# A change to a kernel

A Trainium2 kernel in raw Bass. Each change is traced through the code before it is run; then its result is given, and at the end why.

## The inputs

From the reference program:

~~~python
D_MODEL = 2048
BATCH = 1
SEQ = 1024
DEPTH = 1
CHUNK = 64
HEAD_DIM = 64
N_HEADS = 16
N_KV_HEADS = 2
GROUP = N_HEADS // N_KV_HEADS
ATTN_WIDTH = N_HEADS * HEAD_DIM
KV_WIDTH = N_KV_HEADS * HEAD_DIM
WINDOW = 128
WINDOW_CHUNKS = WINDOW // CHUNK
BAND = WINDOW_CHUNKS * CHUNK
N_BUCKETS = 32
MAX_DISTANCE = 128
CONV_WIDTH = D_MODEL // 2
CONV_K = 3
D_MIX = ATTN_WIDTH + CONV_WIDTH
SPLIT_SIZES = (ATTN_WIDTH, KV_WIDTH, KV_WIDTH, ATTN_WIDTH,
               CONV_WIDTH, CONV_WIDTH, CONV_WIDTH, CONV_WIDTH)
SPLIT_POINTS = tuple(int(s) for s in np.cumsum(SPLIT_SIZES)[:-1])
IN_COLS = int(sum(SPLIT_SIZES))
EPS = 1e-6
NEG = -1e30
kernel_name = "hymba_swa_sink_shortconv_t5bias"
_drawn_inputs = setup_inputs
def setup_inputs(seed: int = 0) -> dict:
    key = jax.random.key(seed)
    ks = jax.random.split(key, 9)
    f32 = jnp.float32
    x = jax.random.normal(ks[0], (BATCH, SEQ, D_MODEL), f32)
    norm_w = 1.0 + 0.02 * jax.random.normal(ks[1], (DEPTH, D_MODEL), f32)
    w_in = jax.random.normal(ks[2], (DEPTH, D_MODEL, IN_COLS), f32) * D_MODEL ** -0.5
    sinks = jax.random.normal(ks[3], (DEPTH, N_HEADS), f32)
    conv_w = jax.random.normal(ks[4], (DEPTH, CONV_K, CONV_WIDTH), f32) * CONV_K ** -0.5
    conv_b = 0.01 * jax.random.normal(ks[5], (DEPTH, CONV_WIDTH), f32)
    w_out = jax.random.normal(ks[6], (DEPTH, D_MIX, D_MODEL), f32) * D_MIX ** -0.5
    rel_bias = 0.5 * jax.random.normal(ks[7], (N_BUCKETS, N_HEADS), f32)
    final_norm_w = 1.0 + 0.02 * jax.random.normal(ks[8], (D_MODEL,), f32)
    return {"x": x, "norm_w": norm_w, "w_in": w_in, "sinks": sinks,
            "conv_w": conv_w, "conv_b": conv_b, "w_out": w_out,
            "rel_bias": rel_bias, "final_norm_w": final_norm_w}
def setup_inputs(seed=0):
    import zlib
    import numpy as np
    out = dict(_drawn_inputs(seed))
    spreads = {}
    factors = {'norm_w': 3.449, 'sinks': 64.0, 'conv_b': 61.587, 'final_norm_w': 8.186, 'rel_bias': 5.706}
    for name, (base, spread) in spreads.items():
        noise = np.random.default_rng([zlib.crc32(name.encode()), seed]).standard_normal(out[name].shape)
        drawn = base * np.exp(spread * noise) if base else spread * noise
        out[name] = __import__('jax').numpy.asarray(drawn.astype(out[name].dtype))
    for name, factor in factors.items():
        out[name] = (out[name] * factor).astype(out[name].dtype)
    return out
~~~

## The kernel

This version passes the check below. Parts that the changes do not touch are left out, as marked.

~~~python
import math
from contextlib import ExitStack
import numpy as np
import concourse.bass as bass
from concourse import mybir
F32 = mybir.dt.float32
F32R = mybir.dt.float32r
ALU = mybir.AluOpType
ACT = mybir.ActivationFunctionType
AX_X = mybir.AxisListType.X
P = 128
D = 2048
# ... lines 13 to 29 left out
N = 512
ST = S // P
KT = D // P
HK = KT // 2
QP = HK // 2
# ... lines 35 to 41 left out
GATES, QKV, CONV0, OUT0, OUT1 = 0, 1, 2, 6, 7
BLOCKS = 8
ORDER = [(2, 1, 3, 6, 7, 5, 4)] + [(2, 1, 6, 7, 5, 3, 4)] * 5 + [(1, 2, 3, 6, 7, 5, 4), (2, 1, 6, 7, 5, 3, 4)]
AT = [{p: i for i, p in enumerate(o)} for o in ORDER]
ON_CHIP = (GATES, OUT0)
# ... lines 47 to 49 left out
LEN = 7 * QP
STEPS = BLOCKS * LEN
# ... lines 52 to 58 left out
def at(b, p, q=0):
    return b * LEN + AT[b][p] * QP + q
def place(n):
    return n // LEN, ORDER[n // LEN][n % LEN // QP], n % QP
# ... lines 63 to 66 left out
def tiles_done(b, p, t):
    return sum(7 * (w - 1) for w in WIDE[:b]) + AT[b][p] * (WIDE[b] - 1) + t + 1
BANK, BANK_BEFORE = {}, {}
def _banks():
    held, free, loose = {}, [0, 1, 2, 3, 4, 5], []
    for b in range(BLOCKS):
# ... lines 73 to 78 left out
        for p in ORDER[b]:
            if (b, p) == (GATES, 3):
# ... lines 81 to 109 left out
def _slots():
    holder, loads, stores = {}, {}, {}
    for n in range(STEPS):
# ... lines 113 to 147 left out
def build(nc, x, norm_w, w_in, sinks, conv_w, conv_b, w_out, rel_bias, final_norm_w, one_hot, out):
    ctx = ExitStack()
    with ctx:
        def sem(name):
            return ctx.enter_context(nc.semaphore(name))
        def sb(name, shape, offset, dt=F32):
            return nc.alloc_sbuf_tensor_at(name, shape, dt, offset=16512 + offset)[(slice(None),) * len(shape)]
# ... lines 155 to 161 left out
        raw = sb("raw", [P, 2, KT, N], 0)
# ... lines 163 to 183 left out
        xw = sb("xw", [P, 2, 2, HK, P], Z + 32 * KB, F32R)
# ... lines 185 to 203 left out
        y_back = [z[:, 0, 0:HK, :].rearrange("p (t a) c -> p t (a c)", t=4),
                  z[:, 0, HK:, :].rearrange("p (t a) c -> p t (a c)", t=4)]
# ... lines 206 to 236 left out
        s1_ready = sem("s1_ready")
        s2_ready = sem("s2_ready")
        s3_ready = sem("s3_ready")
        s4_ready = sem("s4_ready")
# ... lines 241 to 245 left out
        w_lo_ready = sem("w_lo_ready")
# ... lines 247 to 335 left out
        def wait_raw(engine, b, c, q):
            parts = sum(2 if CONV0 <= i < OUT0 else 1 for i in range(b + 1))
            engine.wait_ge(raw_loaded[8 * c + q], 16 * parts)
        block = ctx.enter_context(nc.Block())
        @block.sync
        def _(sp):
            def load_raw(b, c, j):
                k = slice(2 * j, 2 * j + 2)
                if b > 0:
                    p = {(0, 0): 7, (0, 1): 3, (1, 0): 5, (1, 1): 4}[c, j // QP]
                    sp.wait_ge(w_lo_ready, at(b - 1, p, j % QP) + 1)
                if b == GATES:
# ... lines 348 to 350 left out
                elif b < OUT0:
                    m = b - CONV0
                    for r in range(2):
                        op = sp.dma_start(raw[:, c, k, r * 2 * P:(r + 1) * 2 * P],
# ... lines 355 to 361 left out
                sp.dma_start(raw[:, c, k, :], src).then_inc(raw_loaded[8 * c + j], 16)
            def load_more(c, h):
                if (c, h) == (0, 0):
                    sp.wait_ge(x_lo_ready, x_index(at(GATES, 7, QP - 1), 1) + 1)
                sp.dma_start(x_raw[:, c, h * HK:(h + 1) * HK, :],
                             w_in_v[:, h * HK:(h + 1) * HK, K_ROW + c * P:K_ROW + (c + 1) * P]
                             ).then_inc(more_loaded[2 * c + h], 16)
            def load_x(n):
                b, p, q = place(n)
                made = GATES if b < OUT0 else OUT0
# ... lines 372 to 375 left out
                if x_pair(n) > 1 and n - (made + 1) * LEN < 2:
                    sp.wait_ge(x_lo_ready, x_index(at(made, 6, QP - 1), 1) + 1)
                    sp.wait_ge(t3_ready, QP * (1 if made == GATES else 2))
                    sp.wait_ge(t4_ready, QP * (1 if made == GATES else 2))
                for i in range(2):
                    k, turn = S_TURN[at(made, p, q), i]
# ... lines 382 to 384 left out
                sp.dma_start(to.rearrange("p i a c -> p (i a c)").bitcast(F32),
                             x_park[0 if made == GATES else 1, at(made, p, q) % LEN].rearrange("p i c -> p (i c)")
# ... lines 387 to 427 left out
            def load_qk(u):
# ... lines 429 to 431 left out
                for c in range(2):
                    half = slice(c * HEAD, (c + 1) * HEAD)
# ... lines 434 to 457 left out
            def load_mix(h, j):
                k = slice(2 * j, 2 * j + 2)
                sp.wait_ge(o_stored, 16 * UNITS)
                if j >= QP:
                    sp.wait_ge(conv_stored[h], 16 * (j - QP + 1))
                if (h, j // QP) == (1, 0):
                    sp.wait_ge(conv_step, conv_count(OUT0 - 1, 20))
                if (h, j // QP) == (1, 1):
# ... lines 466 to 505 left out
            for j in (4, 5, 6, 7, 0, 1):
                load_raw(GATES, 0, j)
            for n in range(-3, STEPS):
                if n + 3 < STEPS and (n + 3) // LEN not in ON_CHIP and n + 3 >= LEN:
# ... lines 510 to 519 left out
                b, p, q = place(n)
                i = AT[b][p]
                if b == GATES and n < 2:
                    load_x_tile(6 + n)
                    load_raw(GATES, 0, 2 + n)
                if b == GATES and 2 <= n < 6:
                    load_raw(GATES, 1, n - 2)
                    load_raw(GATES, 1, QP + n - 2)
                for quarter in range(4):
# ... lines 529 to 539 left out
                    if b == GATES:
# ... lines 541 to 561 left out
                    elif b < OUT0:
                        if b == CONV0 and (i, q, quarter) == (0, 1, 0):
                            store_qkv(3, 1, 0)
                            load_bias()
                            load_qk(0)
                            load_v(0)
                        if b > CONV0 and (i, q, quarter) == (0, 0, 2):
                            store_conv(b - 1, 1)
                        if b > CONV0 and (i, q, quarter) == (0, 2, 2):
                            store_conv(b - 1, 0)
                        if b == OUT0 - 1 and quarter == 2:
                            if i == 5:
                                load_mix(0, q)
                            if i == 6 and q < 3:
                                load_mix(0, QP + q)
                    elif b == OUT0:
                        if (i, q, quarter) == (0, 0, 2):
                            store_conv(b - 1, 1)
                        if (i, q, quarter) == (0, 2, 2):
                            store_conv(b - 1, 0)
                            for j in range(4, 7):
                                load_mix(1, j)
                            load_mix(0, 7)
                        if (i, q, quarter) == (0, 3, 2):
                            load_mix(1, 7)
                            for j in range(4):
                                load_mix(1, j)
                        if (i, q, quarter) == (3, 0, 0):
                            store_y(0, 0, 0)
                        if (i, q, quarter) == (6, 3, 2):
                            store_y(1, 1, 1)
                    elif b == OUT1:
                        if (i, q, quarter) == (0, 0, 3):
                            store_y(2, 0, 1)
                        if (i, q, quarter) == (0, 3, 0):
                            store_y(3, 1, 0)
                        if (i, q, quarter) == (1, 0, 0):
                            load_final_row()
                            load_back(0)
                            load_back(1)
                if n + 2 < STEPS:
                    b, p, q = place(n + 2)
                    if b + 1 < BLOCKS:
                        if p == 3:
                            load_raw(b + 1, 0, QP + q)
                        elif p == 7:
                            load_raw(b + 1, 0, q)
                        elif p == 5:
                            load_raw(b + 1, 1, q)
                        elif p == 4:
                            load_raw(b + 1, 1, QP + q)
                for l in (2 * n + 3, 2 * n + 4):
                    if 0 <= l < 2 * STEPS and l // (2 * LEN) in ON_CHIP and (l >= 3):
                        store_x(l // 2, l % 2)
            for h in (1, 0):
                for t in range(4):
                    store_out(h, t)
            sp.wait_ge(out_stored, 16 * 3 * ST)
        @block.gpsimd
        def _(pool):
            pool.memset(ident[:, :], 0.0).then_inc(ident_zero, 1)
            pool.memset(minus_half, -0.5).then_inc(minus_half_ready, 1)
            pool.wait_ge(ident_zero, 1)
            pool.affine_select(out=ident[:, :], in_=ident[:, :], compare_op=ALU.not_equal, fill=1.0, base=0,
                               pattern=[[-1, P]], channel_multiplier=1).then_inc(ident_ready, 1)
            pool.wait_ge(minus_half_ready, 1)
# ... lines 628 to 651 stand in the diff
                pool.wait_ge(more_loaded[2], 16)
                pool.wait_ge(more_loaded[3], 16)
                pool.tensor_tensor(a21, a21, a22, ALU.add).then_inc(more_s_ready, 1)
            def more_s2():
                pool.wait_ge(more_lo_ready, AT[QKV][1] + 1)
                pool.wait_ge(more_s_ready, 1)
                pool.tensor_tensor(a11, a21, a11, ALU.subtract).then_inc(more_s_ready, 1)
            def more_s4():
                pool.wait_ge(more_lo_ready, AT[QKV][2] + 1)
                pool.wait_ge(more_s_ready, 2)
                pool.tensor_tensor(a12, a12, a11, ALU.subtract).then_inc(more_s_ready, 1)
            def more_s3():
                pool.wait_ge(more_lo_ready, AT[QKV][6] + 1)
                pool.wait_ge(more_s_ready, 3)
                pool.tensor_tensor(a11, a22, a11, ALU.subtract).then_inc(more_s_ready, 1)
            def add_resid(b, i):
                c, h = ((0, 0), (1, 1), (0, 1), (1, 0))[i]
                if i == 0:
                    pool.wait_ge(sum_ready, sum_count(b, ORDER[b][1], 3))
                elif i == 3:
                    pool.wait_ge(copy_ready, copy_count(b, 7, 3))
                    pool.wait_ge(sum_ready, sum_count(b, 5, 3))
                else:
                    pool.wait_ge(sum_ready, sum_count(b, 3 if i == 2 and b == OUT1 else 5, 3))
                d0 = ((b - OUT0) * 2 + c) * N
                pool.dma_start(e[:, i, :, :], x_v[:, h * 4:h * 4 + 4, d0:d0 + N], accum_op=ALU.add
                               ).then_inc(resid_added[i], 16)
            def weight_y(t):
                pool.wait_ge(final_row_loaded, 16)
                pool.wait_ge(y_back_loaded[0], 16)
                pool.tensor_tensor(y_back[0][:, t, :], y_back[0][:, t, :], final_row[:, 0:2 * N], ALU.mult
                                   ).then_inc(y_weighted, 1)
                pool.wait_ge(y_squared, 16 + t + 1)
                pool.tensor_tensor(e[:, 0, t, :], e[:, 0, t, :], final_row[:, 2 * N:3 * N], ALU.mult
                                   ).then_inc(y_weighted, 1)
            def y_inv_std(i):
                tile = (4 + i) % 8
                pool.wait_ge(y_var_ready, i + 1)
                pool.tensor_tensor(y_rstd[:, tile:tile + 1], y_var[:, tile:tile + 1], minus_half, ALU.pow
                                   ).then_inc(y_rstd_ready, 1)
            for t in range(4):
                x_inv_std(t)
# ... lines 694 to 719 stand in the diff
                    elif (i, q) == (1, 3):
                        more_s2()
                    elif (i, q) == (2, 0):
                        more_s4()
                    elif (i, q) == (3, 1):
                        more_s3()
                if n < OUT0 * LEN:
                    continue
                b, p, q = place(n)
                i = AT[b][p]
                if (i, q) == (2, 0):
                    add_resid(b, 0)
                if b == OUT0:
                    if (i, q) == (6, 0):
                        for j in (1, 2, 3):
                            add_resid(b, j)
                else:
                    if (i, q) == (5, 0):
                        add_resid(b, 3)
                        add_resid(b, 1)
                        for t in range(4):
                            weight_y(t)
                    if (i, q) == (6, 0):
                        add_resid(b, 2)
            for i in range(ST):
                y_inv_std(i)
        @block.scalar
        def _(act):
            def w_hi(n):
                b, p, q = place(n)
                c, h = W_HOME[p]
# ... lines 751 to 763 stand in the diff
                act.activation(w_ring[:, n % NW, :, 0, :], raw[:, c, k:k + 2, :], ACT.Copy).then_inc(w_hi_ready, 1)
            def x_hi(n, i):
                b, p, q = place(n)
                h, k = X_HOME[p]
                kt16 = k * HK + 2 * q + i
                made = 0 if b == GATES else 1
                if p in (1, 2, 3):
                    if b == GATES:
                        act.wait_ge(hn_ready, PLACED_AT[4 * h + 3, kt16 // 4] + 1)
                    else:
                        act.wait_ge(mix_loaded[8 * h + kt16 // 2], 16)
                elif p == 6:
                    act.wait_ge(t2_ready, QP * made + q + 1)
                elif p == 7:
                    act.wait_ge(t3_ready, QP * made + q + 1)
                elif p == 5:
                    act.wait_ge(t1_ready, QP * made + q + 1)
                else:
                    act.wait_ge(t4_ready, QP * made + q + 1)
                for was, j in X_BEFORE[n, i]:
                    act.wait_ge(step_done, was + 1)
                    if was // LEN in ON_CHIP:
                        act.wait_ge(x_stored[S_TURN[was, j][0]], S_TURN[was, j][1])
                act.activation(x_halves(n)[i][:, 0, :], z[:, h, kt16, :], ACT.Copy).then_inc(x_hi_ready, 1)
            def square_x(t):
                act.wait_ge(x_tile_loaded[t % 4], 16 * (t // 4 + 1))
                if t >= 1:
                    act.wait_ge(x_squared, t)
                act.activation(square, x_tile[t % 4].rearrange("p (a c) -> p a c", c=P), ACT.Square,
                               accum_out=x_ssq[:, t:t + 1]).then_inc(x_squared, 1)
            def copy_out(b, p, t):
                to = (0, 2, 3)[COPIED[b].index(p)]
                if t == 0:
                    if to == 0:
                        if b == GATES:
                            act.wait_ge(x_turned, PLACED_AT[4, 1] + 1)
                        elif b == QKV:
                            act.wait_ge(gate_ready, 8)
                            act.wait_ge(gate_stored[0], 16)
                        elif b == CONV0:
                            act.wait_ge(qkv_stored, 16 * 4)
                        elif b <= OUT0:
                            act.wait_ge(conv_step, conv_count(b - 1, 17))
                        else:
                            act.wait_ge(y_stored[0], 16)
                    elif to == 2:
                        if b == GATES:
                            act.wait_ge(x_turned, PLACED_AT[6, 1] + 1)
                        elif b == QKV:
                            act.wait_ge(gate_stored[2], 16)
                        elif b == CONV0:
                            act.wait_ge(qkv_stored, 16 * 12)
                        elif b <= OUT0:
                            act.wait_ge(conv_step, conv_count(b - 1, 20))
                        else:
                            act.wait_ge(y_stored[2], 16)
                    else:
                        if b == GATES:
                            act.wait_ge(x_turned, PLACED_AT[7, 1] + 1)
                        elif b == QKV:
                            act.wait_ge(gate_stored[3], 16)
                        elif b == CONV0:
                            act.wait_ge(qkv_stored, 16 * 16)
# ... lines 827 to 832 left out
                else:
                    act.wait_ge(step_done, at(b, p, QP - 1) + 1)
                act.activation(e_tile(b, to, t), banks[:, BANK[b, p, t], :], ACT.Copy).then_inc(copy_ready, 1)
            def tanh_gate(i, half):
                to = (1, 0, 0, 0)[i]
                p = (ORDER[GATES][1], 5, 5, 4)[i]
                act.wait_ge(sum_ready, sum_count(GATES, p, 3))
# ... lines 840 to 845 left out
                pair = slice(2 * half, 2 * half + 2)
                act.activation(e[:, to, pair, :], e[:, i, pair, :], ACT.Tanh, scale=0.5).then_inc(gate_tanh, 1)
            def more_hi(p):
                i = AT[QKV][p]
# ... lines 850 to 860 left out
                if i >= 2:
                    act.wait_ge(step_done, at(QKV, ORDER[QKV][i - 2], QP - 1) + 1)
                act.activation(xw[:, i % 2, 0, :, :], x_raw[:, c, h * HK:(h + 1) * HK, :], ACT.Copy
# ... lines 864 to 890 left out
            def move_o_lo(u):
                act.wait_ge(pv_done, u + 1)
                for par in range(2):
                    rows, other = (slice(i * HEAD, (i + 1) * HEAD) for i in (par, 1 - par))
# ... lines 895 to 930 left out
            for n in range(STEPS):
                b, p, q = place(n)
                i = AT[b][p]
                for quarter in range(4):
                    if q == QP - 1 and quarter > 0 and p in COPIED[b]:
                        copy_out(b, p, quarter - 1)
                    if quarter == 0 and n > 0 and q == 0:
                        was_b, was_p, _ = place(n - 1)
# ... lines 939 to 951 left out
                    if quarter == 0:
                        l = 2 * n + 3
                        if l < 2 * STEPS and l // (2 * LEN) in ON_CHIP:
                            x_hi(l // 2, l % 2)
                        if n + 2 < STEPS:
                            w_hi(n + 2)
                        l += 1
                        if l < 2 * STEPS and l // (2 * LEN) in ON_CHIP:
# ... lines 960 to 962 left out
                    if quarter == 2 and q == QP - 2:
                        if b == QKV and i < 6:
                            more_hi(ORDER[QKV][i + 1])
                        if b == GATES and i == 6:
                            more_hi(ORDER[QKV][0])
                    if b == GATES:
# ... lines 969 to 971 left out
                            tanh_gate(1, quarter // 2)
                        if (i, q) == (6, 2) and quarter in (0, 1):
                            tanh_gate(2, quarter)
                    elif b == QKV:
                        if (i, q) == (0, 0) and quarter in (1, 3):
                            tanh_gate(3, quarter // 2)
                        if (i, q, quarter) == (2, 0, 1):
                            qkv_hi(0)
                        if (i, q, quarter) == (5, 0, 1):
                            qkv_hi(1)
                        if (i, q, quarter) == (6, 0, 1):
                            qkv_hi(2)
                    elif b <= OUT0:
                        if b == CONV0 and (i, q, quarter) == (0, 0, 1):
                            qkv_hi(3)
                        if b > CONV0 and (i, q, quarter) == (0, 0, 1):
                            tanh_conv(b - 1, 0)
                        if b < OUT0 and (i, q, quarter) == (5, 0, 2):
                            tanh_conv(b, 1)
                    if b >= OUT0:
                        if i == 2 and q == 2:
                            square_y(b, 0, quarter)
                        if b == OUT0 and i == 6 and q == 2:
                            square_y(b, 1, quarter)
                        if b == OUT1 and i == 0 and q == 0:
                            square_y(OUT0, 2, quarter)
                        if b == OUT1 and i == 0 and q == 1:
                            square_y(OUT0, 3, quarter)
                        if b == OUT1 and i == 5 and q == 2:
                            square_y(b, 1, quarter)
                        if b == OUT1 and i == 6 and q == 2:
                            square_y(b, 2, quarter)
            for t in range(4):
                square_y(OUT1, 3, t)
                scale_y(t)
        @block.vector
        def _(dve):
            def w_lo(n):
                b, p, q = place(n)
                c, h = W_HOME[p]
                k = h * HK + 2 * q
                dve.wait_ge(w_hi_ready, n + 1)
                dve.tensor_tensor(w_ring[:, n % NW, :, 1, :], raw[:, c, k:k + 2, :], w_ring[:, n % NW, :, 0, :],
                                  ALU.subtract).then_inc(w_lo_ready, 1)
            def x_lo(n, i):
                b, p, q = place(n)
                h, k = X_HOME[p]
                half = x_halves(n)[i]
                dve.wait_ge(x_hi_ready, x_index(n, i) + 1)
                dve.tensor_tensor(half[:, 1, :], z[:, h, k * HK + 2 * q + i, :], half[:, 0, :], ALU.subtract
                                  ).then_inc(x_lo_ready, 1)
            def x_variance(t):
                dve.wait_ge(x_squared, t + 1)
                dve.tensor_scalar(x_var[:, t:t + 1], x_ssq[:, t:t + 1], 1.0 / D, EPS, ALU.mult, ALU.add
                                  ).then_inc(x_var_ready, 1)
            def scale_x(t):
                dve.wait_ge(x_rstd_ready, t + 1)
                dve.tensor_scalar(x_tile[t % 4], x_tile[t % 4], x_rstd[:, t:t + 1], None, ALU.mult).then_inc(x_normed, 1)
            def place_hn(t, g):
                i = PLACED_AT[t, g]
                if (t, g) == (7, 2):
                    dve.wait_ge(x_squared, ST)
                dve.wait_ge(x_turned, i + 1)
                dve.tensor_tensor(z[:, t // 4, 4 * g:4 * g + 4, t % 4 * P:(t % 4 + 1) * P],
# ... lines 1036 to 1041 stand in the diff
                    dve.wait_ge(hn_ready, PLACED_AT[7, q // 2] + 1)
                else:
                    dve.wait_ge(mix_loaded[q], 16)
                    dve.wait_ge(mix_loaded[8 + q], 16)
                dve.tensor_tensor(z[:, 1, k, :], z[:, 1, k, :], z[:, 0, k, :], ALU.subtract).then_inc(t1_ready, 1)
            def t2(b, q):
                k, high = slice(2 * q, 2 * q + 2), slice(HK + 2 * q, HK + 2 * q + 2)
                dve.wait_ge(x_lo_ready, x_index(at(b, 3, q), 1) + 1)
                dve.wait_ge(t1_ready, (QP if b == OUT0 else 0) + q + 1)
                dve.tensor_tensor(z[:, 1, high, :], z[:, 1, high, :], z[:, 1, k, :], ALU.subtract).then_inc(t2_ready, 1)
            def t3(b, q):
                k, high = slice(2 * q, 2 * q + 2), slice(HK + 2 * q, HK + 2 * q + 2)
                dve.wait_ge(x_lo_ready, x_index(at(b, 1, q), 1) + 1)
                dve.wait_ge(t2_ready, (QP if b == OUT0 else 0) + q + 1)
                dve.tensor_tensor(z[:, 0, k, :], z[:, 1, high, :], z[:, 0, k, :], ALU.subtract).then_inc(t3_ready, 1)
            def t4(b, q):
                high = slice(HK + 2 * q, HK + 2 * q + 2)
                dve.wait_ge(x_lo_ready, x_index(at(b, 2, q), 1) + 1)
                dve.wait_ge(t2_ready, (QP if b == OUT0 else 0) + q + 1)
                dve.tensor_tensor(z[:, 0, high, :], z[:, 1, high, :], z[:, 0, high, :], ALU.subtract).then_inc(t4_ready, 1)
            def sums(b, p, t):
                if t == 0 and p == 5:
                    if b == QKV:
                        dve.wait_ge(gate_stored[1], 16)
                    elif b == CONV0:
                        dve.wait_ge(qkv_stored, 16 * 8)
                    elif CONV0 < b <= OUT0:
                        dve.wait_ge(conv_stored[1], 16 * (b - CONV0))
                    elif b == OUT1:
                        dve.wait_ge(y_stored[1], 16)
                if b == OUT1 and p == 4 and t == 3:
                    dve.wait_ge(step_done, STEPS - TAIL + 1)
                elif t < WIDE[b] - 1:
                    dve.wait_ge(tile_done, tiles_done(b, p, t))
                else:
                    dve.wait_ge(step_done, at(b, p, QP - 1) + 1)
                ps = banks[:, BANK[b, p, t], :]
                e0, e1, e2, e3 = (e_tile(b, i, t) for i in range(4))
                if p in (1, 2):
                    dve.wait_ge(copy_ready, copy_count(b, ORDER[b][0], t))
                    dve.tensor_tensor(e0, e0, ps, ALU.add).then_inc(sum_ready, 1)
                elif p == 6:
                    dve.wait_ge(copy_ready, copy_count(b, 3, t))
                    dve.tensor_tensor(e2, e2, ps, ALU.add).then_inc(sum_ready, 1)
                elif p == 5 and b in ON_CHIP:
                    dve.wait_ge(copy_ready, copy_count(b, 7, t))
                    dve.tensor_tensor(e1, e3, ps, ALU.add)
                    dve.wait_ge(sum_ready, sum_count(b, 6, t))
                    dve.tensor_tensor(e2, e2, ps, ALU.add).then_inc(sum_ready, 1)
                elif p == 5:
                    dve.wait_ge(copy_ready, copy_count(b, 7, t))
                    dve.tensor_tensor(e1, e3, ps, ALU.add).then_inc(sum_ready, 1)
                elif p == 3:
                    dve.wait_ge(copy_ready, copy_count(b, 6, t))
                    dve.tensor_tensor(e2, e2, ps, ALU.add).then_inc(sum_ready, 1)
                else:
                    dve.wait_ge(sum_ready, sum_count(b, 5, t))
                    if b >= OUT0:
                        dve.wait_ge(resid_added[3], 16 * (b - OUT0 + 1))
                    dve.tensor_tensor(e3, e3, ps, ALU.subtract).then_inc(sum_ready, 1)
            def silu_gate(i, half):
                at_tanh = (1, 0, 0, 0)[i]
                pair = slice(2 * half, 2 * half + 2)
                dve.wait_ge(gate_tanh, 2 * i + half + 1)
                dve.scalar_tensor_tensor(out=e[:, i, pair, :], in0=e[:, at_tanh, pair, :], scalar=1.0,
                                         in1=e[:, i, pair, :], op0=ALU.add, op1=ALU.mult).then_inc(gate_ready, 1)
            def more_lo(p):
                i = AT[QKV][p]
                c, h = W_HOME[p]
                dve.wait_ge(more_hi_ready, i + 1)
                dve.tensor_tensor(xw[:, i % 2, 1, :, :], x_raw[:, c, h * HK:(h + 1) * HK, :], xw[:, i % 2, 0, :, :],
                                  ALU.subtract).then_inc(more_lo_ready, 1)
            def qkv_lo(i):
                dve.wait_ge(qkv_hi_ready, 2 * i + 2)
                dve.tensor_tensor(e[:, i, :, :].bitcast(F32R), e[:, i, :, :], stage[:, :, :], ALU.subtract
                                  ).then_inc(qkv_lo_ready, 1)
                dve.tensor_tensor(e_more[:, i, :].bitcast(F32R), e_more[:, i, :], stage_more[:, :], ALU.subtract
# ... lines 1119 to 1125 left out
            def attention_setup():
# ... lines 1127 to 1131 left out
                for kv in range(KVH):
                    for par in range(2):
                        rows = slice(par * CHUNK, (par + 1) * CHUNK)
# ... lines 1135 to 1137 left out
            def shift_logits(u):
# ... lines 1139 to 1145 left out
                dve.scalar_tensor_tensor(out=logits[kv][:, :, lo:BAND], in0=logit_ps[:, :, 1, lo:],
                                         scalar=-SCALE, in1=bias[:, kv * PAIRS:(kv + 1) * PAIRS, lo:],
                                         op0=ALU.mult, op1=ALU.add).then_inc(logits_read, 1)
                dve.wait_ge(logits_read, u * 2 + 1)
                dve.scalar_tensor_tensor(out=logits[kv][:, :, lo:BAND], in0=logit_ps[:, :, 0, lo:],
                                         scalar=-SCALE, in1=logits[kv][:, :, lo:BAND],
                                         op0=ALU.mult, op1=ALU.add).then_inc(logits_read, 1)
# ... lines 1153 to 1166 left out
            def turn_p_lo(u):
                dve.wait_ge(pt_hi_ready, u + 1)
                dve.tensor_tensor(pt_lo[:, :], pt_ps, pt_hi[:, :], ALU.subtract).then_inc(pt_lo_ready, 1)
            def gate_output(u):
# ... lines 1171 to 1173 left out
                for par in range(2):
                    rows = slice(par * HEAD, (par + 1) * HEAD)
                    op = dve.tensor_tensor(o_mix[rows, :, :], o_ps[rows, par, :, :], o_lo[rows, :, :], ALU.add)
# ... lines 1177 to 1188 left out
            def conv_taps(b, h, taps_now):
                first = 9 if h else 2
                for tap in taps_now:
                    for g in range(2):
# ... lines 1193 to 1197 left out
                        if tap == 2:
                            dve.tensor_scalar(y, u, taps[:, 2, col:col + 1], taps[:, 3, col:col + 1],
                                              ALU.mult, ALU.add).then_inc(conv_step, 1)
                        else:
                            dve.scalar_tensor_tensor(out=y, in0=u, scalar=taps[:, tap, col:col + 1], in1=y,
                                                     op0=ALU.mult, op1=ALU.add).then_inc(conv_step, 1)
            def conv_mix(b, h):
# ... lines 1205 to 1208 left out
                dve.scalar_tensor_tensor(out=gate, in0=at_tanh, scalar=1.0, in1=gate, op0=ALU.add, op1=ALU.mult
# ... lines 1210 to 1215 left out
            def y_variance(i):
                tile = (4 + i) % 8
                dve.wait_ge(y_squared, (16 + 12 if i < 4 else 16 + 12 + i - 3))
                dve.tensor_reduce(y_ssq[:, tile:tile + 1], ssq[:, tile, :], AX_X, ALU.add).then_inc(y_ssq_ready, 1)
                dve.wait_ge(y_ssq_ready, i + 1)
                dve.tensor_scalar(y_var[:, tile:tile + 1], y_ssq[:, tile:tile + 1], 1.0 / D, EPS, ALU.mult, ALU.add
# ... lines 1222 to 1238 left out
            dve.tensor_copy(cols[:, :], banks[:, 7, 0:(TAPS + 1) * GROUPS + KT]).then_inc(cols_ready, 1)
            dve.wait_ge(cols_ready, 1)
            x_variance(0)
            scale_x(0)
            for t in range(4):
                if t < 3:
                    x_variance(t + 1)
                place_hn(t, 2)
                if t < 3:
                    scale_x(t + 1)
                place_hn(t, 3)
            w_lo(0)
            x_lo(0, 0)
            x_lo(0, 1)
            for t in range(2):
                for g in range(2):
                    place_hn(t, g)
            w_lo(1)
            x_lo(1, 0)
            for n in range(STEPS):
                b, p, q = place(n)
                i = AT[b][p]
                for quarter in range(4):
                    if q == QP - 1 and quarter > 0 and p in ADDED[b] and not (b == OUT1 and p == 4):
                        sums(b, p, quarter - 1)
                    if quarter == 0 and n > 0 and q == 0:
                        was_b, was_p, _ = place(n - 1)
                        if was_p in ADDED[was_b]:
                            for t in range(3, WIDE[was_b]):
                                sums(was_b, was_p, t)
                    if quarter == 0:
                        l = 2 * n + 3
                        if l < 2 * STEPS and l // (2 * LEN) in ON_CHIP:
                            x_lo(l // 2, l % 2)
                    u, o = unit_at(n, quarter)
                    if 0 <= u < UNITS:
                        if o == 1:
                            shift_logits(u)
                        elif o == 4:
                            normalise(u)
                        elif o == 9:
                            turn_p_lo(u)
                    if o == 2 and 0 < u <= UNITS:
                        gate_output(u - 1)
                    if quarter == 1:
                        if n + 2 < STEPS:
                            w_lo(n + 2)
                        l = 2 * n + 4
                        if l < 2 * STEPS and l // (2 * LEN) in ON_CHIP:
                            x_lo(l // 2, l % 2)
                    if b == GATES:
                        if n == 0 and quarter == 2:
                            for t in (2, 3):
                                for g in range(2):
                                    place_hn(t, g)
                        if 1 <= n < 5 and quarter == 3:
                            x_variance(3 + n)
                        if 2 <= n < 6:
                            if quarter == 0:
                                scale_x(2 + n)
                            elif quarter == 2:
                                place_hn(2 + n, 2)
                                place_hn(2 + n, 3)
# ... lines 1302 to 1307 stand in the diff
                        if first <= l < first + QP:
                            t1(b, l - first)
                        if 7 <= l < 7 + QP:
                            t2(b, l - 7)
                        if 10 <= l < 10 + QP:
                            t3(b, l - 10)
                        if 14 <= l < 14 + QP:
                            t4(b, l - 14)
                    if quarter == 3 and q == QP - 2:
                        if b == QKV and i < 6:
                            more_lo(ORDER[QKV][i + 1])
                        if b == GATES and i == 6:
                            more_lo(ORDER[QKV][0])
                    if b == GATES:
                        if (i, q) == (2, 1) and quarter in (1, 3):
                            silu_gate(0, quarter // 2)
                        if (i, q) == (6, 0) and quarter in (2, 3):
                            silu_gate(1, quarter - 2)
                        if (i, q) == (6, 2) and quarter in (1, 2):
                            silu_gate(2, quarter - 1)
                    elif b == QKV:
                        if (i, q) == (0, 0) and quarter in (2, 3):
                            silu_gate(3, quarter - 2)
                        if (i, q, quarter) == (0, 1, 2):
                            relative_table()
                        if (i, q, quarter) == (2, 0, 3):
                            qkv_lo(0)
                        if (i, q, quarter) == (5, 0, 3):
                            qkv_lo(1)
                        if (i, q, quarter) == (6, 0, 3):
                            qkv_lo(2)
                    elif b <= OUT0:
                        if b == CONV0 and (i, q, quarter) == (0, 0, 3):
                            qkv_lo(3)
                        if b == CONV0 and (i, q, quarter) == (0, 2, 2):
                            attention_setup()
                        if b > CONV0 and (i, q, quarter) == (0, 0, 3):
                            conv_mix(b - 1, 0)
                        if b < OUT0:
                            if (i, q, quarter) == (2, 0, 2):
                                conv_u(b, 0)
                            if (i, q) == (2, 1) and quarter in (1, 2, 3):
                                conv_taps(b, 0, (3 - quarter,))
                            if (i, q, quarter) == (6, 0, 1):
                                conv_u(b, 1)
                            if (i, q) == (6, 0) and quarter in (2, 3):
                                conv_taps(b, 1, (4 - quarter,))
                            if (i, q, quarter) == (6, 1, 0):
                                conv_taps(b, 1, (0,))
                            if (i, q, quarter) == (6, 1, 2):
                                conv_mix(b, 1)
                    if b == OUT1 and (i, q) == (6, 2) and quarter == 3:
                        for j in range(4):
                            y_variance(j)
            for t in range(4):
                finish_1(t)
            for t in range(4):
                sums(OUT1, 4, t)
                y_variance(4 + t)
                finish_0(t)
        @block.tensor
        def _(pe):
            def turn_x(t, g):
# ... lines 1371 to 1393 left out
            def product(b, p, kt, t, n):
                bank = banks[:, BANK[b, p, t], :]
                w, a = w_ring[:, n % NW, kt % 2, :, :], x_halves(n)[kt % 2]
                goes_on = p in (6, 7) or (p == 3 and b not in ON_CHIP)
                first = kt == 0 and not goes_on
                for i, (wi, xi) in enumerate(((0, 0), (0, 1), (1, 0))):
# ... lines 1400 to 1403 left out
                    else:
                        left, right = xw[:, AT[b][p] % 2, wi, kt, :], a[:, xi, :]
                    op = pe.matmul(bank, left, right, start=(first and i == 0), stop=(kt == HK - 1 and i == 2),
                                   skip_group_check=goes_on)
                return op
            def wait_operands(n):
                b, p, q = place(n)
                pe.wait_ge(w_lo_ready, n + 1)
# ... lines 1412 to 1415 left out
                if b == QKV and q == 0:
                    pe.wait_ge(more_lo_ready, AT[b][p] + 1)
# ... lines 1418 to 1452 left out
            def extras(n, quarter):
# ... lines 1454 to 1463 left out
                if (n, quarter) == (QKV * LEN + 1, 0):
                    pe.wait_ge(rel_loaded, 32)
                    pe.wait_ge(sum_ready, sum_count(GATES, 4, 3))
# ... lines 1467 to 1482 left out
            for n in range(STEPS - TAIL):
                b, p, q = place(n)
                for t in range(WIDE[b]):
# ... lines 1486 to 1491 left out
                    for kt in (2 * q, 2 * q + 1):
                        op = product(b, p, kt, t, n)
                    if q == QP - 1 and t < WIDE[b] - 1:
                        op.then_inc(tile_done, 1)
                op.then_inc(step_done, 1)
            for n in range(STEPS - TAIL, STEPS):
                wait_operands(n)
            for t in range(4):
                for n in range(STEPS - TAIL, STEPS):
                    q = place(n)[2]
                    for kt in (2 * q, 2 * q + 1):
                        op = product(OUT1, 4, kt, t, n)
# ... lines 1504 to 1521 left out
~~~

## The check

Each version is built for the chip and then run in the instruction-level simulator with its race detector on. The run must end, and the outputs must be finite and agree with the reference within bounds. A version can fail by a data race, a semaphore race, a deadlock, NaN or inf, wrong values, a read of memory that it has not written, or a refusal by the build. The simulator fills memory that was never written with NaN and refuses most reads of bytes that still belong to an earlier tile. The race detector takes semaphore waits and drains, with what follows from them, as order. Queue order serves between TensorE's matmuls and transposes, except in the row-tile case below; on another engine it does not order a compute instruction's write after an earlier compute instruction's read, whatever the distance. It also counts as data races, when nothing orders them, two engines on one PSUM bank and 32-partition quadrant, reads included; two matmuls from different row tiles of one tiling mode into one bank and quadrant; and two Pool instructions in which different Q7 cores both read or both write the same 16 partitions, the cores being counted from each operand's start partition. A wait on an engine's compute instruction covers its earlier compute instructions. Most reads of SBUF or PSUM bytes last written under another tensor's name are refused, padding included.

## Change 1, to the kernel above

~~~diff
--- before.py
+++ after.py
@@ -628,24 +628,6 @@
             def x_inv_std(t):
                 pool.wait_ge(x_var_ready, t + 1)
                 pool.tensor_tensor(x_rstd[:, t:t + 1], x_var[:, t:t + 1], minus_half, ALU.pow).then_inc(x_rstd_ready, 1)
-            def s1(b, kt):
-                wait_raw(pool, b, 1, kt // 2)
-                wait_raw(pool, b, 1, QP + kt // 2)
-                pool.tensor_tensor(raw[:, 1, kt, :], raw[:, 1, kt, :], raw[:, 1, HK + kt, :], ALU.add).then_inc(s1_ready, 1)
-            def s2(b, kt):
-                pool.wait_ge(w_lo_ready, at(b, 1, kt // 2) + 1)
-                pool.wait_ge(s1_ready, 8 * b + kt + 1)
-                pool.tensor_tensor(raw[:, 0, kt, :], raw[:, 1, kt, :], raw[:, 0, kt, :], ALU.subtract).then_inc(s2_ready, 1)
-            def s4(b, kt):
-                pool.wait_ge(w_lo_ready, at(b, 2, kt // 2) + 1)
-                pool.wait_ge(s2_ready, 8 * b + kt + 1)
-                pool.tensor_tensor(raw[:, 0, HK + kt, :], raw[:, 0, HK + kt, :], raw[:, 0, kt, :], ALU.subtract
-                                   ).then_inc(s4_ready, 1)
-            def s3(b, kt):
-                pool.wait_ge(w_lo_ready, at(b, 6, kt // 2) + 1)
-                pool.wait_ge(s4_ready, 8 * b + kt + 1)
-                pool.tensor_tensor(raw[:, 0, kt, :], raw[:, 1, HK + kt, :], raw[:, 0, kt, :], ALU.subtract
-                                   ).then_inc(s3_ready, 1)
             a11, a12 = x_raw[:, 0, 0:HK, :], x_raw[:, 0, HK:, :]
             a21, a22 = x_raw[:, 1, 0:HK, :], x_raw[:, 1, HK:, :]
             def more_s1():
@@ -694,26 +676,8 @@
             for n in range(-2, STEPS):
                 if 0 <= n < 4:
                     x_inv_std(4 + n)
-                if 2 <= n < 6:
-                    for kt in (2 * n - 4, 2 * n - 3):
-                        s1(GATES, kt)
-                        s2(GATES, kt)
-                elif 6 <= n < 10:
-                    for kt in (2 * n - 12, 2 * n - 11):
-                        s4(GATES, kt)
                 b, p, q = place(n + 2) if n + 2 < STEPS else (BLOCKS, 0, 0)
                 i = AT[b][p] if b < BLOCKS else 0
-                if GATES < b < BLOCKS:
-                    for kt in (2 * q, 2 * q + 1):
-                        if i == 0:
-                            s1(b, kt)
-                        if p == 1:
-                            s2(b, kt)
-                        if i == 1:
-                            s4(b, kt)
-                if p == 6:
-                    for kt in (2 * q, 2 * q + 1):
-                        s3(b, kt)
                 if b == QKV:
                     if (i, q) == (0, 2):
                         more_s1()
@@ -751,13 +715,13 @@
                 if p in (1, 2, 4):
                     wait_raw(act, b, c, h * QP + q)
                 if p == 3:
-                    act.wait_ge(s4_ready, 8 * b + 2 * q + 2)
+                    act.wait_ge(s4_ready, QP * b + q + 1)
                 elif p == 6:
-                    act.wait_ge(s2_ready, 8 * b + 2 * q + 2)
+                    act.wait_ge(s2_ready, QP * b + q + 1)
                 elif p == 7:
-                    act.wait_ge(s3_ready, 8 * b + 2 * q + 2)
+                    act.wait_ge(s3_ready, QP * b + q + 1)
                 elif p == 5:
-                    act.wait_ge(s1_ready, 8 * b + 2 * q + 2)
+                    act.wait_ge(s1_ready, QP * b + q + 1)
                 if n >= NW:
                     act.wait_ge(step_done, n - NW + 1)
                 k = h * HK + 2 * q
@@ -1036,6 +1000,26 @@
                                   banks[:, TURN_BANKS[i], :].rearrange("p (k s) -> p k s", k=4),
                                   norm_col[:, 4 * g:4 * g + 4].unsqueeze(2).to_broadcast([P, 4, P]), ALU.mult
                                   ).then_inc(hn_ready, 1)
+            def s1(b, q):
+                k, high = slice(2 * q, 2 * q + 2), slice(HK + 2 * q, HK + 2 * q + 2)
+                wait_raw(dve, b, 1, q)
+                wait_raw(dve, b, 1, QP + q)
+                dve.tensor_tensor(raw[:, 1, k, :], raw[:, 1, k, :], raw[:, 1, high, :], ALU.add).then_inc(s1_ready, 1)
+            def s2(b, q):
+                k = slice(2 * q, 2 * q + 2)
+                dve.wait_ge(w_lo_ready, at(b, 1, q) + 1)
+                dve.wait_ge(s1_ready, QP * b + q + 1)
+                dve.tensor_tensor(raw[:, 0, k, :], raw[:, 1, k, :], raw[:, 0, k, :], ALU.subtract).then_inc(s2_ready, 1)
+            def s4(b, q):
+                k, high = slice(2 * q, 2 * q + 2), slice(HK + 2 * q, HK + 2 * q + 2)
+                dve.wait_ge(w_lo_ready, at(b, 2, q) + 1)
+                dve.wait_ge(s2_ready, QP * b + q + 1)
+                dve.tensor_tensor(raw[:, 0, high, :], raw[:, 0, high, :], raw[:, 0, k, :], ALU.subtract).then_inc(s4_ready, 1)
+            def s3(b, q):
+                k, high = slice(2 * q, 2 * q + 2), slice(HK + 2 * q, HK + 2 * q + 2)
+                dve.wait_ge(w_lo_ready, at(b, 6, q) + 1)
+                dve.wait_ge(s4_ready, QP * b + q + 1)
+                dve.tensor_tensor(raw[:, 0, k, :], raw[:, 1, high, :], raw[:, 0, k, :], ALU.subtract).then_inc(s3_ready, 1)
             def t1(b, q):
                 k = slice(2 * q, 2 * q + 2)
                 if b == GATES:
@@ -1302,6 +1286,22 @@
                         if 3 <= n < 7 and quarter == 0:
                             place_hn(1 + n, 0)
                             place_hn(1 + n, 1)
+                    if quarter == 2:
+                        if 2 <= n < 6:
+                            s1(GATES, n - 2)
+                            s2(GATES, n - 2)
+                        if 5 <= n < 9:
+                            s4(GATES, n - 5)
+                        wb, wp, wq = place(n + 2) if n + 2 < STEPS else (BLOCKS, 0, 0)
+                        if GATES < wb < BLOCKS:
+                            if AT[wb][wp] == 0:
+                                s1(wb, wq)
+                            if wp == 1:
+                                s2(wb, wq)
+                            if AT[wb][wp] == 1:
+                                s4(wb, wq)
+                        if wp == 6:
+                            s3(wb, wq)
                     if b in ON_CHIP and quarter == 2:
                         l = n % LEN
                         first = 6 if b == GATES else 5
~~~

### Trace

1. The hunks in order.
 - Pool function block: `s1`, `s2`, `s4`, `s3` (one `kt` each, on `raw`, incrementing `s1_ready` to `s4_ready`) are removed.
 - Pool loop: their calls are removed. `x_inv_std`, `more_s*`, `add_resid` and `b, p, q = place(n + 2)` stay.
 - ScalarE `w_hi`: four waits change from `8 * b + 2 * q + 2` to `QP * b + q + 1`.
 - VectorE function block: `s1(b, q)` to `s4(b, q)` are added. Each handles two `kt` slices, `[128, 2, 512]` F32, with one increment.
 - VectorE loop: calls are added at `quarter == 2`, before the `t1` to `t4` block, using new names `wb, wp, wq`.

2. Counts. D = 2048, so KT = 16, HK = 8 and QP = 4. Each function runs for q = 0..3 per block, giving 4 increments per block. Before q there are `QP * b` from earlier blocks, and q's own makes `QP * b + q + 1`. For b = 0, q = 0 that is 1. For b = 3, q = 2 it is 15. For b = 7, q = 3 it is 32, and 8 blocks give 32 in total. The block 0 calls are `s1(GATES, n - 2)` and `s2(GATES, n - 2)` for n = 2..5 (q 0..3) and `s4(GATES, n - 5)` for n = 5..8 (q 0..3). `s3` comes from `wp == 6` with no block condition, so it covers block 0 at n = 10..13. Every wait in `w_hi` and inside the new functions uses the new scale. Nothing is missed in the printed lines.

3. Does a new instruction wait on a `w_lo` that sits behind it in the same queue? `s2` waits `w_lo_ready, at(b, 1, q) + 1`.
 - Block 0: `at` = 4 + q, so it needs `w_lo(4 + q)`, issued at n = 2 + q, quarter 1. `s2(GATES, q)` is at n = 2 + q, quarter 2, behind it.
 - Later blocks: `wp == 1` means n + 2 = at(b, 1, q). `w_lo(n + 2)` is issued at quarter 1 of the same n.
 - `s3` with `wp == 6` has the same arrangement.
 - `s4` waits for product 2. In the (2, 1, ...) orders that product is position 0, four steps earlier. In block 6, order (1, 2, 3, ...), it is position 1 and `w_lo(n + 2)` is again at quarter 1. Block 0 needs `w_lo(q)` at n = 5 + q.
 Quarter 1 before quarter 2 closes this, narrowly.

4. Order between the new functions. Block 6 has product 1 at position 0, so `s1` and `s2` are issued together, `s1` first. In the (2, 1, ...) blocks `s2` and `s4` are both due at position 1, `s2` first. `s3` is at position 2 or later. No function waits on a later one.

5. Does `w_hi` then starve `w_lo` ahead of the producer? The tightest case is block 0, product 3 at steps 8..11. `w_lo(8)` is at n = 6, quarter 1, and needs `w_hi(8)`, which needs `s4(GATES, 0)` at n = 5, quarter 2. `w_lo(11)` is at n = 9 and needs `s4(GATES, 3)` at n = 8, quarter 2. Each is three quarters ahead. Block 0 product 6 (steps 12..15) has `s2` at n = 2..5. Product 7 (steps 16..19) has `w_lo` at n = 14..17 and `s3` at n = 10..13. In a middle block, product 6 at position 2 has `w_lo` at 28b + 6 + q, with `s2` at 28b + 2 + q. Block 6 product 3 has `w_lo` at 174 + q, with `s4` at 170 + q. No cycle.

6. VectorE now blocks on raw loads, which it did not for `s1` before. Can the sync queue be waiting on VectorE work behind `s1`?
 - Block 0: `s1(GATES, 0)` at n = 2, quarter 2, needs `load_raw(GATES, 1, 0)` and `(1, 4)`, issued at the start of sync step 2. The sync queue first passes `store_x` for l = 5, 6. Those halves are made by `x_lo` at VectorE n = 1, quarters 0 and 1. For q = 1 the sync queue passes l = 7, 8, made at n = 2, quarters 0 and 1, ahead of `s1`. For q = 3, l = 11, 12 are made at n = 4.
 - Block b + 1: `load_raw(b + 1, 1, QP + q)` is at sync step 28b + 22 + q and waits `w_lo(28b + 24 + q)`, issued at VectorE step 28b + 22 + q, quarter 1. `s1(b + 1, q)` is at 28b + 26 + q. That leaves four steps.
 - Sync waits near there: `load_x(28)` at sync step 25 needs `t3` and `t4` of block 0, finished by n = 17. In block 5, `load_mix(0, q)` from step 160 waits `o_stored` for all units. `load_x(164)` stands behind it at step 161, so the units have to end before product step 164, while VectorE first blocks at step 166. `load_mix(0, QP + q)` needs at most three `conv_stored[0]` stores, the last issued by `store_conv(4, 0)` early in block 5. `store_y(1, 1, 1)` is at step 195, after the last block 7 load at 193.
 - Lines 348-350, 510-519, 529-539, 541-561 and the body of `unit_at` are left out. The printed lines show no cycle.

7. Read after write on one engine. The Trainium skill (VectorE page) warns that the DRAIN does not make a same-engine read-after-write safe and that a semaphore does. `s2` reads `raw[:, 1, k, :]` and waits `s1_ready`. `s4` reads `raw[:, 0, k, :]` and waits `s2_ready`. `w_lo` of products 5, 6, 3 and 7 reads what `s1`, `s2`, `s4` and `s3` wrote. It waits `w_hi_ready`, whose `w_hi` waited the matching counter. All close.

8. Write after read. `s2` overwrites `raw[:, 0, k, :]`, read by ScalarE and VectorE for product 1. The `w_lo_ready` wait covers `w_lo`, and `w_lo` waited `w_hi`. `s4` has the same cover for product 2. `s3` overwrites it after product 6 through `w_lo_ready`, and after the read by `s4` through `s4_ready`. `s1` overwrites only its own input, once both loads have landed through `wait_raw`.

9. Loads over `raw`. Slot (0, low) waits product 7's `w_lo`, which lies behind `s3` and `s4`. Slot (0, high) waits product 3's, behind `s4`. Slot (1, low) waits product 5's, behind `s1` and `s2`. Slot (1, high) waits product 4's, behind `s1` and `s3`. The readers are now on the engine that increments `w_lo_ready`, and a wait covers that engine's earlier instructions. The same waits put the next increments of `raw_loaded` after the `wait_raw` of the new `s1`, so there is no semaphore race. Each `s*_ready` has one incrementing engine.

10. What the removal leaves on Pool. `more_s1` still waits `more_loaded`. `more_s2` to `more_s4` wait `more_lo_ready` and `more_s_ready`. `add_resid` waits `sum_ready` or `copy_ready`. None took its order from the removed operations. In the last two VectorE trips `wp` is 0 and `wb` is 8, so no call is made, and `b, p, q` used later in the loop are not rebound.

11. Legality and values. Both inputs and the output are F32 in SBUF on 128 partitions from partition 0, so there is no differing start quadrant. Slices `2q:2q+2` and `HK+2q:HK+2q+2` cover the same kt pairs as before. The four formulas are unchanged and no buffer is added.

12. Weighing: no fault was found. The riskiest access is `s2` overwriting `raw[:, 0, k, :]` on VectorE while waiting for that queue's own `w_lo`. `dve.wait_ge(w_lo_ready, at(b, 1, q) + 1)` orders it, and `w_lo(n + 2)` at quarter 1 keeps it from hanging. The remaining risk is a hidden sync wait or a hidden user of the old counts. The forecast is a pass.

Verdict before the run: it passes the check (chance of passing: 90 in 100).

### Result

The version passed the check. It also gave the right result on a Trainium2 chip.

## Why change 1 passed

A near version deadlocked:

~~~text
DeadlockException: Deadlock detected!
simulate(): machine quiescent with 7 timeline(s) still parked — deadlock:
  Core 0: ACT waits for DVE, DVE waits for ACT.
  Core 0: ACT is stuck at I-2098 (EventSemaphore, just before kernel.py:728): s4_ready (Sem135) is 0 and must be >= 1. DVE I-4134 (TensorTensor, kernel.py:1017) would add 1, but comes 3 instructions after I-4129, where DVE is stuck; 31 more instructions would add to it.
  Core 0: DVE is stuck at I-4129 (TensorTensor, kernel.py:978): w_hi_ready (Sem140) is 8 and must be >= 9. ACT I-2099 (Activation, kernel.py:728) would add 1, but comes 1 instruction after I-2098, where ACT is stuck; 215 more instructions would add to it.
[cut]
~~~

From that version to this one:

~~~diff
--- before.py
+++ after.py
@@ -1291,6 +1291,6 @@
                             s1(GATES, n - 2)
                             s2(GATES, n - 2)
-                        elif 6 <= n < 10:
-                            s4(GATES, n - 6)
+                        if 5 <= n < 9:
+                            s4(GATES, n - 5)
                         wb, wp, wq = place(n + 2) if n + 2 < STEPS else (BLOCKS, 0, 0)
                         if GATES < wb < BLOCKS:
~~~

Moving `s1` to `s4` onto VectorE puts producers in the same in-order queue as the `w_lo` calls that need them indirectly. The narrowest such place is block 0, product 3, which occupies steps 8 to 11. `w_lo(8)` is called at n = 6, quarter 1, and waits `dve.wait_ge(w_hi_ready, n + 1)`, which is 9. `w_hi(8)` on ScalarE waits `act.wait_ge(s4_ready, QP * b + q + 1)`, which is 1. In this version `if 5 <= n < 9:` with `s4(GATES, n - 5)` issues the first `s4` at n = 5, quarter 2, three quarters before `w_lo(8)`. The other three keep that distance.

The near version used `elif 6 <= n < 10:` with `s4(GATES, n - 6)`, so the first `s4` came at n = 6, quarter 2, behind `w_lo(8)`. Its message shows this: VectorE stuck at I-4129 with `w_hi_ready` 8, needing 9; ScalarE stuck at I-2098 with `s4_ready` 0, needing 1; and the VectorE instruction that would add 1, I-4134, still behind I-4129.

The rule, shown by the message, is that a parked wait holds back everything behind it on its engine. Later blocks have more room: `s4` comes fifteen quarters, almost four steps, ahead of product 3's `w_lo` in block 6. The data order is kept by the waits on `w_lo_ready`, `s1_ready`, `s2_ready` and `s4_ready`. The result also reports a correct chip run.

The trace in hindsight. Step 5 decided it: it named block 0, product 3 as tightest and found each `s4` three quarters before the `w_lo` that needs it, the gap whose loss deadlocked the near version. Recounted, its steps agree.

Step 4 is false for block 0: "In the (2, 1, ...) blocks `s2` and `s4` are both due at position 1". Block 0 begins (2, 1) too, but has `s2` at n = 2 to 5 and `s4` at n = 5 to 8. The order found still holds, since `s2(GATES, q)` comes three steps before `s4(GATES, q)`.

Step 12 puts the main risk on `s2`, while the near version broke at `s4`. Step 6 rested partly on left-out sync lines, and step 8 on the left-out `W_HOME`. The pass settles the doubts about a hidden sync wait and a hidden user of the old counts, for this version.

To carry over. When a producer moves onto an engine that also waits, through another engine, for its result, check by step and quarter that every producer call precedes the call needing it. Check the specially scheduled first block apart from the regular ones.
